# A change to a kernel

A Trainium2 kernel in raw Bass. Each change is traced through the code before it is run; then its result is given, and at the end why.

## The inputs

From the reference program:

~~~python
D_MODEL = 1024
BATCH = 1
SEQ = 512
DEPTH = 2
N_A = DEPTH // 2
N_B = DEPTH - N_A
POOL_WINDOWS = (2, 4, 8, 16)
N_POOL_GROUPS = len(POOL_WINDOWS)
GROUP_CH = D_MODEL // N_POOL_GROUPS
HEAD_DIM = 64
N_Q_HEADS = D_MODEL // HEAD_DIM
N_KV_HEADS = 4
Q_PER_KV = N_Q_HEADS // N_KV_HEADS
WINDOW = 128
BLOCK = 128
ROPE_THETA = 10000.0
ATTN_SCALE = 1.0 / math.sqrt(HEAD_DIM)
NEG_INF = -1e30
D_FF = 2816
CONV_WIDTH = 3
RMS_EPS = 1e-6
N_MIXERS = 2
N_A_LAYERS = (DEPTH + 1) // 2
N_B_LAYERS = DEPTH // 2
NORM_EPS = 1e-5
D_FF_2 = 4 * D_MODEL
N_MOD = 6
S5_WIDTH = D_MODEL
S5_GROUP = 16
S5_GROUPS = S5_WIDTH // S5_GROUP
S5_STATE = 64
S5_CHUNK = 128
S5_DT_MIN = 0.001
S5_DT_MAX = 0.1
M2_D_INNER = 2 * D_MODEL
M2_HEADDIM = 64
M2_HEADS = M2_D_INNER // M2_HEADDIM
M2_GROUPS = 4
M2_HPG = M2_HEADS // M2_GROUPS
M2_STATE = 128
M2_CONV = 4
M2_CHUNK = 128
M2_CONV_DIM = M2_D_INNER + 2 * M2_GROUPS * M2_STATE
M2_IN_DIM = M2_D_INNER + M2_CONV_DIM + M2_HEADS
M2_DT_MIN = 0.001
def setup_inputs(seed=0):
    out = dict(first_inputs(seed))
    for name, value in second_inputs(seed + 1).items():
        if name != "x":
            out[name + "_2"] = value
    return out
def setup_inputs(seed=0):
    import zlib
    import numpy as np
    out = dict(_drawn_inputs(seed))
    spreads = {}
    factors = {'ffn_conv_b': 3.481,
     'norm_mix_g_2': 5.718,
     'norm_mlp_g_2': 3.869,
     's5_lambda_re_2': 64.0,
     's5_lambda_im_2': 64.0,
     's5_log_dt_2': 64.0,
     's5_b_re_2': 64.0,
     's5_b_im_2': 64.0,
     's5_c_re_2': 64.0,
     's5_c_im_2': 64.0,
     's5_b_glu_2': 8.0,
     'm2_conv_b_2': 43.194,
     'm2_d_2': 52.16,
     'm2_norm_g_2': 25.917}
    for name, (base, spread) in spreads.items():
        noise = np.random.default_rng([zlib.crc32(name.encode()), seed]).standard_normal(out[name].shape)
        drawn = base * np.exp(spread * noise) if base else spread * noise
        out[name] = jnp.asarray(drawn.astype(out[name].dtype))
    for name, factor in factors.items():
        out[name] = (out[name] * factor).astype(out[name].dtype)
    return out
~~~

## The kernel

This version passes the check below. Parts that the changes do not touch are left out, as marked.

~~~python
from contextlib import ExitStack, contextmanager
import numpy as np
import concourse.bass as bass
from concourse import mybir
P = 128
T = 512
D = 1024
DC = D // P
FF = 2816
FC = FF // P
FH = FC // 2
MC = 4 * D // P
# ... lines 13 to 17 left out
NB = T // P
# ... lines 19 to 24 left out
PHASES = [
# ... lines 26 to 28 left out
    ("kproj", 1, TILE, None), ("vproj", 1, TILE, None),
    ("qproj", 4, TILE, None), ("oproj", 6, TILE, None),
# ... lines 31 to 40 left out
FIRST = {}
_n = 0
for _name, _tiles, _w, _e in PHASES:
    FIRST[_name] = _n
# ... lines 45 to 98 left out
    def after(self, k=1):
# ... lines 100 to 116 left out
def build(nc, weights, ada, c_row, vecs, consts, x_in, x_rows, pos_in, s5_b, s5_c, out):
    f32, f32r, i32 = mybir.dt.float32, mybir.dt.float32r, mybir.dt.int32
    ALU, ACT, AX = mybir.AluOpType, mybir.ActivationFunctionType, mybir.AxisListType
    ADD, SUB, MUL, MAX, POW = ALU.add, ALU.subtract, ALU.mult, ALU.max, ALU.pow
# ... lines 121 to 125 left out
    KB = 1024
# ... lines 127 to 136 left out
    tg, tv, gl = place("tg", 2 * T), place("tv", 2 * T), place("gl", 2 * T)
    sq, sqsum, rstd = place("sq", 2 * T), place("sqsum", T), place("rstd", T)
    vec, mod = place("vec", NV), place("mod", 2 * ADA)
    gain, rcol = place("gain", DC), place("rcol", NB)
    mod_at = place("mod_at", 2)
    ident, ones = place("ident", P), place("ones", P)
# ... lines 143 to 155 left out
    cosT, sinT = rstd, place("sin", T, offset=A0 + 54 * KB)
# ... lines 157 to 176 left out
    table5 = [place("table5", D, offset=A0 + 24 * KB), gl, tg, tv]
# ... lines 178 to 193 left out
    xdt, x_skip = place("xdt", T, offset=S0 + 8 * KB), place("x_skip", T, offset=S0 + 10 * KB)
# ... lines 195 to 199 left out
    lmat = [place("lmat", 2 * T, offset=A0 + 24 * KB), place("lmat_far", 2 * T, offset=F0)]
# ... lines 201 to 209 left out
    def near(i):
        return 0 if i < 3 * NB else 1
# ... lines 212 to 223 left out
    def per_head(t, i):
        grp, c = divmod(i, NB)
        o = c * 32 + 8 * grp
        return t[:, o:o + 8].rearrange("p (a o) -> p a o", o=1).broadcast_to([P, 8, 64])
    ps = nc.psum_tensor("ps", [P, 8 * T], f32).__enter__()
    def bank(b, cols=T, p0=0, p1=P, off=0):
        return ps[p0:p1, b * T + off:b * T + off + cols]
    NORM, SUMS = 4, 6
# ... lines 232 to 237 left out
    def spread(h):
        return bank(NORM + h, TH, off=h * TH)
# ... lines 240 to 258 left out
    LATE_BANKS = [b for u in ((FIRST["oproj"]) % 2, (FIRST["oproj"] + 1) % 2) for b in (2 * u, 2 * u + 1)]
    def keys(t, j, off=0):
# ... lines 261 to 273 left out
    def chunk(t, c, n=1):
        return t[:, c * T:(c + n) * T] if isinstance(c, int) else t[:, bass.ds(c * T, n * T)]
# ... lines 276 to 278 left out
    def sem(name):
        if name not in sems:
            sems[name] = nc.semaphore(name).__enter__()
        return sems[name]
# ... lines 283 to 292 left out
    w_hi_done, w_split, tile_done = sem("w_hi_done"), sem("w_split"), sem("tile_done")
# ... lines 294 to 305 left out
    def tile_at(g):
        return g + 4
# ... lines 308 to 310 left out
    def _(sp):
# ... lines 312 to 333 left out
        for name, tiles, width, _ in PHASES:
            if name == "s5_glu":
                sp.wait_ge(tile_done, tile_at(FIRST["s5_in"] - 1))
# ... lines 337 to 370 left out
            if name == "pool":
                sp.dma_start(vec[:, 0:gains], vecs[:, 0:gains]).then_inc(sem("ident_landed"), 16)
                sp.dma_start(ident[:, :], consts[:, 0:P]).then_inc(sem("ident_landed"), 16)
# ... lines 374 to 385 left out
    def _(pe):
# ... lines 387 to 401 left out
        def linear_tile(name, k_chunks, outs, src_hi, src_lo, ready, base):
# ... lines 403 to 422 left out
            last.then_inc(tile_done, 1)
# ... lines 424 to 455 left out
        def out_pair(name, k_chunks, outs, hi, lo, at):
            e = EMPTY[name]
            for h in range(2):
                for t in range(2):
                    u = (g.n + t) % 2
                    if h == 0:
                        pe.wait_ge(w_hi_done, 2 * (g.n + t) + 1)
                        pe.wait_ge(acc_free[e], fr[e].n - 1 + t)
                    else:
                        pe.wait_ge(half_free, C["half"].n + t + 1)
                    last = half_tile(t, h, (2 * u, 2 * u + 1), k_chunks, outs, hi, lo, None, at, False, None if h else 2 * (g.n + t + 1))
                    last.then_inc(tile_done if h else half_done, 1)
            C["half"].after(2)
            g.after(2)
            fr[e].after(2)
        def starts(name):
            before = EMPTY[order[order.index(name) - 1]]
            for k in ("act", "dve"):
                pe.wait_ge(acc_free[k], freed[k][name] - (k == before))
                assert fr[k].n == freed[k][name]
            return before
        def in_pair(names, outs, hi, lo, base, at, banks=None, late=None, by_rows=False):
            before = starts(names[0])
            for h in range(2):
                for t in range(2):
                    u, e = (g.n + t) % 2, EMPTY[names[t]]
                    rows = by_rows and (t, h) == (1, 0)
                    if h == 0:
                        pe.wait_ge(w_hi_done if rows else w_split, 2 * (g.n + t + 1) - rows)
                        if t and before:
                            pe.wait_ge(acc_free[before], freed[before][names[0]])
                        if e:
                            pe.wait_ge(acc_free[e], fr[e].now(1))
                            fr[e].after()
                    last = half_tile(t, h, banks[t] if banks else (2 * u, 2 * u + 1), DC, outs[t], hi, lo, (h_ready, base + h * DC), at, not rows,
                                     2 * (g.n + t + 1) if rows else None)
                    if h:
                        last.then_inc(tile_done, 1)
            g.after(2)
        def phase(name, k_chunks, outs, hi, lo, ready, base, then=None, first=0, last=0):
            e = EMPTY[name]
            before = EMPTY[order[order.index(name) - 1]]
            if not first:
                starts(name)
            tiles_left = TILES[name] - first - last
            if then:
                for s in range(tiles_left):
                    if s and before:
                        pe.wait_ge(acc_free[before], freed[before][name])
                    linear_tile(name, k_chunks, outs, hi, lo, ready, base)
                    then(s)
                return
            n, peel = divmod(tiles_left, 2)
            per = [(g, 2)] + ([(fr[e], 2)] if e else [])
            with rounds(pe, n, *per):
                for s in range(2):
                    if s and before:
                        pe.wait_ge(acc_free[before], freed[before][name])
                    linear_tile(name, k_chunks, outs, hi, lo, ready, base)
            if peel:
                linear_tile(name, k_chunks, outs, hi, lo, ready, base)
        def norm_sum(h=None):
            pe.wait_ge(sq_added, ADDS[C["sum"].n])
            for b in range(NB)[blocks(h)]:
                last = nc.tensor.matmul(bank(SUMS, 1, off=b), sqsum[:, b * P:(b + 1) * P], ones[:, 0:1], start=True, stop=True)
            last.then_inc(norm_sum_done, 1)
            C["sum"].after()
        def norm_spread(h=None):
            pe.wait_ge(rstd_ready, C["spread"].after())
            for b in range(NB)[blocks(h)]:
                last = nc.tensor.matmul(bank(NORM + (h or 0), P, off=b * P), rcol[:, b:b + 1].broadcast_to([P, P]), ident[:, :],
                                        start=True, stop=True)
            last.then_inc(rstd_spread, 1)
        def start_sum(name, c):
            b0, col = START_SUM[name]
            pe.wait_ge(sem("start_act"), START_STEP[f"{name}_sq{c}"])
            nc.tensor.matmul(bank(b0, TH, off=col), ones[:, :], sq[:, c % 4 * TH:(c % 4 + 1) * TH], start=(c == 0),
                             stop=(c == DC - 1)).then_inc(sem("start_pe") if c < DC - 1 else norm_sum_done, 1)
        def start_col(name, n):
            b0, col = START_COL[name]
            h = int(name[1])
            pe.wait_ge(std_done, n)
            for b in range(2):
                last = nc.tensor.matmul(bank(b0, 1, off=col + b), rstd[0:1, h * TH + b * P:h * TH + (b + 1) * P], ident[0:1, 0:1], start=True, stop=True)
            last.then_inc(sem("start_pe"), 1)
        def batch_sum(name, second):
            b0, col = START_SUM[name]
            pe.wait_ge(sem("start_act"), START_STEP[f"{name}_sq{4 * second + 3}"])
            for i in range(4):
                last = nc.tensor.matmul(bank(b0, TH, 32 * i, 32 * i + 32, off=col), ones[:, 0:32], sq[:, i * TH:(i + 1) * TH], start=not second, stop=bool(second))
            last.then_inc(norm_sum_done if second else sem("start_pe"), 1)
        def batch_col(name):
            b0, col = START_COL[name]
            pe.wait_ge(sem("start_act"), START_STEP[f"{name}_part"])
            for b in range(2):
                last = nc.tensor.matmul(bank(b0, 1, off=col + b), rstd[:, TH + b * P:TH + (b + 1) * P], ones[:, 0:1], start=True, stop=True)
            last.then_inc(sem("start_pe"), 1)
        sum_of, spread_of = [lambda: norm_sum(0), lambda: norm_sum(1)], [lambda: norm_spread(0), lambda: norm_spread(1)]
        def mix_batch(name, src, n=4, late=False, more=True):
            pe.wait_ge(sem("start_act"), START_STEP[f"{name}_sq{n + 3 if late else n - 1}"])
            for i in range(n):
                last = nc.tensor.matmul(bank(BATCH, TH, 32 * i, 32 * i + 32), ones[:, 0:32], src[:, i * TH:(i + 1) * TH], start=not late, stop=(not more or late or i == 3))
            last.then_inc(sem("start_pe"), 1)
        def mix_chunks(name, src, *chunks, first=False, stop=False):
            h = int(name[1])
            for c in chunks:
                pe.wait_ge(sem("start_act"), START_STEP[f"{name}_sq{c}"])
                for b in range(2):
                    o = c % 4 * TH + b * P
                    last = nc.tensor.matmul(bank(SUMS, 1, off=2 * h + b), src[:, o:o + P], ones[:, 0:1], start=(first and c == chunks[0] and b == 0), stop=(stop and c == DC - 1 and b == 1))
            return last
        def mix_col(name, last=True):
            h = int(name[1])
            pe.wait_ge(sem("start_act"), START_STEP[f"{name}_part"])
            for b in range(2):
                o = PART[name] + b * P
                ins = nc.tensor.matmul(bank(SUMS, 1, off=2 * h + b), rstd[:, o:o + P], ones[:, 0:1], start=False, stop=(last and b == 1))
            if last:
                ins.then_inc(norm_sum_done, 1)
        def second_norm():
            mix_batch("s0", gl, more=False)
            kept_busy(1, 5, 0)
            mix_chunks("s0", gl, 4, first=True)
            kept_busy(1, 5, 0)
            mix_chunks("s0", gl, 5)
            kept_busy(3, 5, 0)
            mix_col("s0", last=False)
            kept_busy(2, 5, 0)
            mix_chunks("s0", gl, 6, 7, stop=True).then_inc(norm_sum_done, 1)
            kept_busy(1)
            spread_of[0]()
            sum_of[1]()
            kept_busy(6)
        def mixer_root():
            mix_batch("s1", gl, 3, late=True)
            mix_chunks("s1", gl, 7, first=True)
            mix_col("s1")
            kept_busy(1, 0, TH)
            spread_of[1]()
            kept_busy(6, 0, TH)
# ... lines 596 to 619 left out
        def transposed5(s):
# ... lines 621 to 629 left out
            for part, plane in enumerate((gl, sq)):
                for j in range(DC):
                    last = nc.tensor.transpose(bank((6, 4)[part] + j // 4, P, off=(j % 4) * P), plane[:, j * P:(j + 1) * P], ident[:, :])
# ... lines 633 to 657 left out
        def mixed(grp, h, parts=(0, 1)):
# ... lines 659 to 671 left out
            if m:
                last.then_inc(tile_done if h else sem("start_pe"), 1)
# ... lines 674 to 696 left out
        starts("kproj")
# ... lines 698 to 704 left out
        def value_block(h, k):
            hi, lo = KV_IN[h]
            w0 = ((g.n + 1) % 2) * TILE + k * 256
            for n in (2 * h, 2 * h + 1):
                t0, dst = k * T + n * P, bank(n % 2, 256, off=256 * h)
                nc.tensor.matmul(dst, hi[:, t0:t0 + P], w_hi[:, w0:w0 + 256], start=(k == 0), stop=False)
                nc.tensor.matmul(dst, hi[:, t0:t0 + P], w_lo[:, w0:w0 + 256], start=False, stop=False)
                last = nc.tensor.matmul(dst, lo[:, t0:t0 + P], w_hi[:, w0:w0 + 256], start=False, stop=(k == DC - 1))
# ... lines 713 to 736 left out
        pe.wait_ge(acc_free["dve"], freed["dve"]["kproj"])
# ... lines 738 to 753 left out
        key_block(1, 7).then_inc(tile_done, 1)
        value_block(1, 6)
        value_block(1, 7).then_inc(tile_done, 1)
        stream_batch(1, 1)
        g.after(2)
        def scores(j):
# ... lines 760 to 772 left out
            for b in range(2):
                nc.tensor.matmul(as3(bank(b0 + b), 2)[:, :, lo:], unit_r[:, :],
                                 band_r[:, lo:].rearrange("p (o k) -> p o k", o=1).broadcast_to([P, 2, 2 * P - lo]), start=True, stop=False)
            for hh in range(4):
                h = 4 * gkv + hh
                p0, c0, k0 = 64 * (h % 2), (h // 2) * T + n * P, gkv * (P + T) + n * P
                last = nc.tensor.matmul(bank(b0 + hh % 2, 2 * P - lo, off=256 * (hh // 2) + lo), q[p0:p0 + 64, c0:c0 + P],
                                        kdup[p0:p0 + 64, k0 + lo:k0 + 256], start=False, stop=(hh >= 2))
            last.then_inc(sem("s_done"), 1)
        starts("qproj")
        def query_part(t, m, at={}):
# ... lines 784 to 793 left out
            last.then_inc(tile_done if m else sem("even_done"), 1)
        def turned(j):
# ... lines 796 to 798 left out
            for kb_ in range(0 if UNIT[j][0] else 1, 2):
                for hh in range(4):
                    o = (j % 2) * 1024 + hh * 256 + kb_ * P
                    last = nc.tensor.transpose(bank(turned_bank(j) + kb_, P, off=hh * P), s_sb[:, o:o + P], ident[:, :])
# ... lines 803 to 827 left out
        def early_part(p, lo, hi):
# ... lines 829 to 835 left out
            if m and hi == DC:
                last.then_inc(tile_done if t < 2 else sem("oproj_half"), 1)
# ... lines 838 to 869 left out
        for i, t in enumerate(LATE):
# ... lines 871 to 875 left out
            last.then_inc(tile_done, 1)
# ... lines 877 to 879 left out
        def feature5(m):
# ... lines 881 to 885 left out
            if m % 2 == 0:
                last.then_inc(sem("even_done"), 1)
            else:
                last.then_inc(tile_done, 1)
# ... lines 890 to 903 left out
        def kernels5(j):
# ... lines 905 to 915 left out
            for i in range(4):
                rows = slice(32 * i, 32 * i + 32)
                last = nc.tensor.matmul(bank(2 + (j + 1) % 2, 32, 32 * i, 32 * i + 32), skip[rows, 32 * j:32 * j + 32], ident[rows, rows],
# ... lines 919 to 982 left out
        glu_low(4, 5, 6, 7).then_inc(tile_done, 1)
# ... lines 984 to 999 left out
        def rows_turned(s):
# ... lines 1001 to 1003 left out
            for k_, row in enumerate((acs_row, dt_row)):
                for c in range(NB):
                    last = nc.tensor.transpose(bank(6, 32, off=k_ * P + c * 32), row[:, c * P:(c + 1) * P], ident[0:32, 0:32])
# ... lines 1007 to 1019 left out
        last.then_inc(tile_done, 1)
        def xblk(ch, c):
            return xbc[:, ch * T + c * P:ch * T + (c + 1) * P]
        def differences(i, a):
            pe.wait_ge(sem(f"acs_row{a}"), 16 * (i + 1))
            if a:
                pe.wait_ge(sem("below"), 2 * i + 1)
            else:
                pe.wait_ge(sem(f"acs_col{i % 2}"), 16 * (i // 2 + 1))
                if i in (0, 3 * NB):
                    pe.wait_ge(sem("const18"), 48 if i == 0 else 64)
                if i:
                    pe.wait_ge(sem("below"), 2 * i)
            nc.tensor.matmul(bank(6), cols18[i % 2][:, :], rows18[near(i)][:, a * T:(a + 1) * T],
                             start=True, stop=True).then_inc(sem(f"diff{a}"), 1)
        def unit_front(i):
            grp, c = divmod(i, NB)
            if c == 0:
                pe.wait_ge(sem("xbc_done"), 3 + 8 + 4 * (grp + 1))
            if i:
                pe.wait_ge(sem("xdt_done"), i)
                pe.wait_ge(sem("bc_copied"), i)
            else:
                pe.wait_ge(sem("m2_act"), M2_STEP["cdec_done"])
                pe.wait_ge(sem("m2_act"), M2_STEP["rows_copied"])
            for q_ in range(4):
                last = nc.tensor.transpose(bank(5, P, off=q_ * P), xblk(4 * grp + q_, c), ident[:, :])
            last.then_inc(sem("xt_psum"), 1)
            nc.tensor.transpose(bank(7, P), xblk(16 + grp, c), ident[:, :])
            nc.tensor.matmul(bank(7, P, off=P), xblk(16 + grp, c), xblk(20 + grp, c), start=True, stop=True).then_inc(sem("bc_psum"), 1)
            differences(i, 0)
        def z_part(i, part):
            grp, c = divmod(i, NB)
            u = (g.n + part) % 2
            if part == 0 and i:
                pe.wait_ge(sem("zt_done"), i)
            for k in range(4):
                if c == 0 and k % 2 == 0:
                    pe.wait_ge(w_split, 2 * (g.n + part) + k // 2 + 1)
                kk, o = 4 * part + k, u * TILE + k * T
                tok = slice(kk * T + c * P, kk * T + (c + 1) * P)
                nc.tensor.matmul(bank(4), h_hi[:, tok], w_hi[:, o:o + T], start=(kk == 0), stop=False)
                nc.tensor.matmul(bank(4), h_hi[:, tok], w_lo[:, o:o + T], start=False, stop=False)
                last = nc.tensor.matmul(bank(4), h_lo[:, tok], w_hi[:, o:o + T], start=False, stop=(kk == DC - 1))
            if c == NB - 1:
                last.then_inc(tile_done, 1)
            elif part:
                last.then_inc(sem("z_psum"), 1)
        def off_product(i):
            grp, c = divmod(i, NB)
            pe.wait_ge(sem("prev_done"), 3 * grp + c)
            if i == 1:
                pe.wait_ge(acc_free["dve"], freed["dve"]["m2_z"])
            nc.tensor.matmul(bank(1), xblk(20 + grp, c), prev[:, :], start=True, stop=True).then_inc(sem("off_psum"), 1)
        def unit_prepare(i):
            unit_front(i)
            z_part(i, 0)
            differences(i, 1)
            if i % NB:
                off_product(i)
            z_part(i, 1)
            if i % NB == NB - 1:
                g.after(2)
        def unit_outputs(i):
            grp, c = divmod(i, NB)
            if i:
                pe.wait_ge(sem("gated"), i)
            pe.wait_ge(sem("xdt_done"), i + 1)
            pe.wait_ge(sem("m_a"), i + 1)
            for q_ in range(4):
                if q_ == 2:
                    pe.wait_ge(sem("m_b"), i + 1)
                for hh in (2 * q_, 2 * q_ + 1):
                    last = nc.tensor.matmul(bank(0, 64, off=hh * 64), lmat[near(i)][:, hh * P:(hh + 1) * P], xdt[:, hh * 64:(hh + 1) * 64],
                                            start=True, stop=True)
            last.then_inc(sem("y_psum"), 1)
            if c < NB - 1:
                pe.wait_ge(sem("xdtd_done"), 3 * grp + c + 1)
                pe.wait_ge(sem("bc_copied"), i + 1)
                if states_before(i):
                    pe.wait_ge(sem("prev_done"), states_before(i))
                nc.tensor.matmul(bank(2), b_tok, xdtd[:, :], start=True, stop=True).then_inc(sem("st_psum"), 1)
        def unit_back(i):
            pe.wait_ge(sem("ydiag_done"), i + 1)
            if i:
                pe.wait_ge(sem("yn_done"), i)
            for q_ in range(4):
                last = nc.tensor.transpose(bank(3, P, off=q_ * P), y_tok[:, q_ * P:(q_ + 1) * P], ident[:, :])
            last.then_inc(sem("back_psum"), 1)
        unit_prepare(0)
        for k_ in ("act", "dve"):
            pe.wait_ge(acc_free[k_], freed[k_]["m2_z"] - (k_ == "dve"))
        for i in range(UNITS2 - 1):
            unit_outputs(i)
            unit_prepare(i + 1)
            unit_back(i)
        unit_outputs(UNITS2 - 1)
        starts("m2_out")
        def out_part(t, b, ks):
            u = (g.n + t) % 2
            for k in ks:
                if k % 4 == 0:
                    pe.wait_ge(sem("y_lo"), k + 4)
                if k % 8 == 0:
                    pe.wait_ge(w_split, 2 * (g.n + t) + k // 8 + 1)
                last = products(bank(b), u * TILE + k * P, chunk(a_hi, k), chunk(a_lo, k), k == 0, k == ZC - 1)
            return last
        out_part(0, 5, range(8))
        unit_back(UNITS2 - 1)
        out_part(0, 5, range(8, 12))
        pe.wait_ge(sem("prev_done"), 12)
        b1 = 2 * ((g.n + 1) % 2)
        if b1 == 0:
            pe.wait_ge(sem("gated"), UNITS2)
        out_part(1, b1, range(4))
        out_part(0, 5, range(12, ZC)).then_inc(tile_done, 1)
        out_part(1, b1, range(4, ZC)).then_inc(tile_done, 1)
        g.after(2)
        fr["dve"].after(2)
        phase("m2_out", ZC, 1, a_hi, a_lo, sem("y_lo"), 0, first=2, last=2)
        out_pair("m2_out", ZC, 1, a_hi, a_lo, SINGLE_OUT)
        mlp(1)
        def last_sum():
            pe.wait_ge(sq_added, ADDS[C["sum"].n])
            for b in (2, 3):
                nc.tensor.matmul(bank(SUMS, 1, off=b), sqsum[:, b * P:(b + 1) * P], ones[:, 0:1], start=(b == 2), stop=False)
            kept_busy(2)
            pe.wait_ge(sq_ready, ADDS[C["sum"].n] + 1)
            for b in (2, 3):
                last = nc.tensor.matmul(bank(SUMS, 1, off=b), halved(sq, 1, 1)[:, (b - 2) * P:(b - 1) * P], ones[:, 0:1], start=False, stop=(b == 3))
            last.then_inc(norm_sum_done, 1)
            C["sum"].after()
        last_sum()
        kept_busy(1)
        spread_of[1]()
    @block.scalar
    def _(act):
        g, split = Count(), Count()
        C = {k: Count() for k in ("norm", "sq", "x", "hf", "hp", "half", "conv", "prod", "qraw", "land0", "land1")}
        C["free_dve"] = Count(2)
        def split_hi(parts=(0, 1)):
            if split.n >= total:
                return
            u = split.n % 2
            if 0 in parts:
                act.wait_ge(raw_landed[u], C[f"land{u}"].after(16))
                if split.n >= 2:
                    act.wait_ge(tile_done, split.now() + 2)
# ... lines 1168 to 1172 left out
        def tiles(name, body, *counts, splits="first", then=None, first=0, last=0):
            def step():
                if splits == "first":
                    split_hi()
                act.wait_ge(tile_done, tile_at(g.now()))
# ... lines 1178 to 1201 left out
        def norm_std(eps, h=None, scale=1.0, sums=SUMS, off=0):
            act.wait_ge(norm_sum_done, C["norm"].after())
            b = blocks(h)
            nc.scalar.activation(rcol[:, b], bank(sums, b.stop - b.start, off=off + b.start), ACT.Sqrt, bias=eps, scale=scale).then_inc(std_done, 1)
# ... lines 1206 to 1340 left out
        for b in range(NB):
# ... lines 1342 to 1344 left out
            start_step(f"std{b}", nc.scalar.activation(rcol[:, b:b + 1], tok_ss[:, b:b + 1], ACT.Sqrt, bias=EPS_A, scale=1.0 / D))
# ... lines 1346 to 1360 left out
        def mixed_copy(grp):
            act.wait_ge(tile_done, grp + 1)
# ... lines 1363 to 1371 left out
        def batch_std(name):
# ... lines 1373 to 1377 left out
            nc.scalar.activation(rcol[:, 2:4], bank(b0, 2, off=col), ACT.Sqrt, bias=EPS_A, scale=D / 32.0).then_inc(std_done, 1)
# ... lines 1379 to 1422 left out
        def rope_sines(s):
            if s == 5:
                act.wait_ge(sem("angles"), 1)
                nc.scalar.activation(cosT[:, :], sinT[:, :], ACT.Sin, scale=0.5).then_inc(sem("half_sin"), 1)
                nc.scalar.activation(chunk(tv, 1), sinT[:, :], ACT.Sin).then_inc(sem("full_sin"), 1)
        def ffn(layer):
            wcol, bcol = 3 * 2 * FC * layer, 2 * FC * layer
            hidden = Count()
            def conv_glu(u):
                j = hidden.now()
                for m, t in ((0, tg), (1, tv)):
# ... lines 1434 to 1447 left out
            def squares(u):
                act.wait_ge(acc_free["dve"], C["free_dve"].after())
                square(chunk(f, out_chunk.now()), chunk(sq, (u + FIRST[f"ffn{layer}_out_b"]) % 2))
# ... lines 1451 to 1518 left out
        act.wait_ge(tile_done, tile_at(g.n))
# ... lines 1520 to 1526 left out
        act.wait_ge(tile_done, tile_at(g.n))
        act.wait_ge(rstd_ready, C["norm"].n)
        for n in range(NB):
            ins = nc.scalar.activation(v_tok[:, (n + 1) * 256:(n + 2) * 256], bank(n % 2, 256, off=256 * (n // 2)), ACT.Identity, scale=rcol[:, n:n + 1])
# ... lines 1531 to 1535 left out
        nc.scalar.activation(unit_r[:, :], ident[:, :], ACT.Copy)
        nc.scalar.activation(band_r[:, :], masks[:, 256:512], ACT.Copy).then_inc(sem("band_set"), 1)
        def exps(j):
# ... lines 1539 to 1544 left out
            for hh in range(4):
                o = (j % 2) * 1024 + hh * 256 + lo
                nc.scalar.activation(s_sb[:, o:o + 256 - lo], bank(b0 + hh // 2, 256 - lo, off=256 * (hh % 2) + lo), ACT.Exp, scale=0.125,
                                     bias=mx[:, b + 4 + hh:b + 5 + hh], accum_out=mx[:, b + 12 + hh:b + 13 + hh])
            nc.scalar.activation(mx[:, b + 16:b + 20], mx[:, b + 8:b + 12], ACT.Exp).then_inc(sem("exp_done"), 1)
        def query_raw(t, m):
            if m:
                act.wait_ge(tile_done, tile_at(g.n + t))
            else:
                act.wait_ge(sem("even_done"), t + 1)
# ... lines 1555 to 1580 left out
        def take_late(i):
            act.wait_ge(tile_done, tile_at(g.n + 2 + i))
# ... lines 1583 to 1609 left out
        for j in range(EARLY, UNITS):
# ... lines 1611 to 1617 left out
            if done is not None:
                if done < 2:
                    act.wait_ge(tile_done, tile_at(g.n + done))
# ... lines 1621 to 1660 left out
        def decays5(j):
            if j >= 2:
                act.wait_ge(sem("scanned"), 2 * (j - 1))
            row = sv(S5_ROWS["decay"])[:, 4 * j:4 * j + 4].rearrange("p (a o) -> p a o", o=1).broadcast_to([P, 4, P - 1])
            nc.scalar.activation(as3(decay5[j % 2][:, :], 4)[:, :, 1:], row, ACT.Copy).then_inc(sem("decay_set"), 1)
        def feature5(m):
            if m % 2 == 0 and m >= 4:
                act.wait_ge(sem("even_done"), EVEN5 + m // 2 - 1)
            else:
                act.wait_ge(tile_done, tile_at(g.n))
# ... lines 1671 to 1711 left out
        def glu(u, first=None):
            j, b = oc.now(), 2 * u if first is None else first
            nc.scalar.activation(chunk(tg, u), bank(b), ACT.Identity, bias=v("b_glu", j)).then_inc(sem("glu_pre"), 1)
            nc.scalar.activation(chunk(tv, u), bank(b + 1), ACT.Sigmoid, bias=v("b_glu", j + DC)).then_inc(sem("glu_pre"), 1)
            act.wait_ge(acc_free["dve"], xw.after())
            square(chunk(x, j), chunk(sq, (u + FIRST["s5_glu"]) % 2))
            oc.after()
        act.wait_ge(tile_done, tile_at(g.n))
# ... lines 1720 to 1724 left out
        def gate_half(t, h):
            u, j = (g.n + t) % 2, 6 + t
            if h:
                act.wait_ge(tile_done, tile_at(g.n + t))
# ... lines 1729 to 1731 left out
            nc.scalar.activation(halved(tv, u, h), bank(2 * u + 1, TH, off=h * TH), ACT.Sigmoid, bias=v("b_glu", j + DC)).then_inc(sem("glu_pre"), 1)
# ... lines 1733 to 1737 left out
        def mlp(layer):
            ar = Count(4 * FH + 2 * MH * layer)
            rsq = Count(2 * MH * layer)
            def relu(u):
                act.wait_ge(a_ready, ar.now(2))
                nc.scalar.activation(chunk(tg, u), bank(2 * u), ACT.Relu)
                nc.scalar.activation(chunk(tv, u), bank(2 * u + 1), ACT.Relu).then_inc(acc_free["act"], 1)
                for t in (tg, tv):
# ... lines 1746 to 1752 left out
            def squares(u):
                act.wait_ge(acc_free["dve"], xw.after())
                square(chunk(x, oc.now()), chunk(sq, (u + FIRST[f"mlp{layer}_out_b"]) % 2))
# ... lines 1756 to 1776 left out
        act.wait_ge(tile_done, tile_at(g.n))
# ... lines 1778 to 1782 left out
        def conv_silu(u):
            act.wait_ge(sem("xbc_done"), xd.now(2))
            for m, t in ((0, tg), (1, tv)):
# ... lines 1786 to 1791 left out
            nc.scalar.activation(chunk(xbc, xc.now() + 1), chunk(tv, u), ACT.Silu).then_inc(sem("xbc_done"), 1)
# ... lines 1793 to 1818 left out
        def last_taps():
            act.wait_ge(tile_done, tile_at(g.now()))
# ... lines 1821 to 1835 left out
        def below(i, a):
# ... lines 1837 to 1839 left out
            lm = lmat[near(i)][:, a * T:(a + 1) * T]
            nc.scalar.activation(lm, bank(6), ACT.Relu, scale=-1.0).then_inc(sem("below"), 1)
        def decays(i, a, made=False):
            if not made:
                below(i, a)
            lm = lmat[near(i)][:, a * T:(a + 1) * T]
            act.wait_ge(sem("below"), 2 * i + a + 1)
            nc.scalar.activation(lm, lm, ACT.Exp, scale=-1.0).then_inc(sem("exps"), 1)
        def gate_tanh(i):
# ... lines 1849 to 1851 left out
            else:
                act.wait_ge(tile_done, tile_at(FIRST["m2_z"] + 2 * grp + 1))
# ... lines 1854 to 1900 left out
        def squares(u):
            act.wait_ge(acc_free["dve"], xw.after())
            square(chunk(x, oc.now()), chunk(sq, (u + FIRST["m2_out"]) % 2))
# ... lines 1904 to 1908 left out
    def _(dve):
# ... lines 1910 to 1960 left out
        def rstd_of(h=None):
            dve.wait_ge(std_done, C["norm"].after())
            nc.vector.reciprocal(rcol[:, blocks(h)], rcol[:, blocks(h)]).then_inc(rstd_ready, 1)
# ... lines 1964 to 2069 left out
        def evacuated(t, h):
            if h:
                dve.wait_ge(tile_done, tile_at(g.n + t))
# ... lines 2073 to 2075 left out
        def norm_x(gains, dst_hi, dst_lo, shift=None, halves=False, at=None):
            two = lambda ap: as3(ap, 2) if halves else ap
            rs = as3(bank(NORM, 3 * T), 2)[:, :, 0:TH] if halves else bank(NORM)
# ... lines 2079 to 2096 left out
        def post_norm(gain_name, col):
            norm_rstd()
            steps = []
            for c in range(DC + 1):
                if c < DC:
                    steps.append(mark(nc.vector.scalar_tensor_tensor(
                        chunk(f, c), chunk(f, c), v(gain_name, col + c), bank(NORM), MUL, MUL)))
# ... lines 2104 to 2107 left out
        for b in range(NB):
            dve.wait_ge(sem("start_act"), START_STEP[f"std{b}"])
            dve.wait_ge(dve_step, mark(nc.vector.reciprocal(rcol[:, b:b + 1], rcol[:, b:b + 1])))
            ins = nc.vector.tensor_scalar(band_tok[b][:, :], band[:, 0:4 * BW], rcol[:, b:b + 1], None, MUL)
            if b == 0:
                dve.wait_ge(dve_step, mark(ins))
                ins = nc.vector.tensor_scalar(as3(band_tok[0][:, :], 4)[:, :, 0:16], as3(band[:, 4 * BW:], 4), rcol[:, 0:1], None, MUL)
# ... lines 2115 to 2135 left out
        def start_rstd(name):
# ... lines 2137 to 2140 left out
            nc.vector.reciprocal(rcol[:, 2 * h:2 * h + 2], bank(b0, 2, off=col)).then_inc(rstd_ready, 1)
        def batch_rstd():
            dve.wait_ge(std_done, C["norm"].after())
            nc.vector.reciprocal(rcol[:, 2:4], rcol[:, 2:4]).then_inc(rstd_ready, 1)
# ... lines 2145 to 2239 left out
        def rope_angles():
            dve.wait_ge(sem("tables_landed"), 32)
            chain(nc.vector.tensor_copy(cosT[:, :], posi[:, :]))
            chain(nc.vector.tensor_scalar(sinT[:, :], cosT[:, :], v("inv_freq"), None, MUL))
            chain(nc.vector.tensor_scalar(cosT[:, :], sinT[:, :], float(1 / (2 * np.pi)), MAGIC, MUL, ADD))
            chain(nc.vector.tensor_scalar(cosT[:, :], cosT[:, :], MAGIC, None, SUB))
            for part in (TWO_PI_A, TWO_PI_B, TWO_PI_C):
                chain(nc.vector.scalar_tensor_tensor(sinT[:, :], cosT[:, :], -float(part), sinT[:, :], MUL, ADD))
# ... lines 2248 to 2257 left out
        def complex5(n, raw, p_row, q_row, ops, prod, cross, re_done, planes, part=None):
            wide = lambda row: sv(row).rearrange("p (a o) -> p a o", o=1).broadcast_to([P, 32, 16])
# ... lines 2260 to 2281 left out
        def early5(n, piece):
            raw, rows, ops = (b_c, (CR[0], CI[0]), (SUB, ADD)) if n == 0 else (c_c, (RE[n - 1], NIM[n - 1]), (ADD, SUB))
            p_, q_ = (sv(row).rearrange("p (a o) -> p a o", o=1).broadcast_to([P, 32, 16]) for row in rows)
# ... lines 2285 to 2306 left out
        def late5(k):
# ... lines 2308 to 2311 left out
            complex5(n, b_again, CR[k], CI[k], (SUB, ADD), tg, tv, n, planes)
        def turns5(j):
# ... lines 2314 to 2317 left out
            tok = vs("tok", 0, P).rearrange("p (o t) -> p o t", o=1).broadcast_to([P, 4, P])
            phi = sv(S5_ROWS["turn"])[:, 4 * j:4 * j + 4].rearrange("p (a o) -> p a o", o=1).broadcast_to([P, 4, P])
# ... lines 2320 to 2336 left out
        def ffn(layer):
            wcol = 3 * 2 * FC * layer
            hidden = Count()
            def conv_glu(u, end=None):
                j = hidden.now()
                for s in (1, 2):
                    for m, t in ((0, tg), (1, tv)):
# ... lines 2344 to 2356 left out
                else:
# ... lines 2358 to 2360 left out
                    nc.vector.tensor_tensor(chunk(gl, u), chunk(gl, u), chunk(tv, u), MUL).then_inc(prod_done, 1)
                dve.wait_ge(a_hi_done, C["a_hi"].after())
                nc.vector.tensor_tensor(chunk(a_lo, slot.now()), chunk(gl, u), chunk(a_hi, slot.now()).bitcast(f32),
                                        SUB).then_inc(a_ready, 1)
                if end is not None:
                    split_lo((1,))
                hidden.after()
                slot.after()
            def nothing(u):
                pass
            out_chunk = Count()
            def add_out(u):
                dve.wait_ge(tile_done, tile_at(g.now()))
                d = chunk(f, out_chunk.now())
                nc.vector.tensor_tensor(d, d, bank(2 * u), ADD).then_inc(acc_free["dve"], 1)
                out_chunk.after()
            for half in "ab":
                slot = Count()
                tiles(f"ffn{layer}_in_{half}", conv_glu, (hidden, 1), (slot, 1), (C["conv"], 2), (C["step"], 2), (C["a_hi"], 1),
                      ada="in_" + half, splits="inside",
                      ada_last=not (layer and half == "a"), final=lambda u: conv_glu(u, (FH * (2 * layer + "ab".index(half) + 1), freed["dve"][f"ffn{layer}_in_{half}"] + FH)))
                if half == "a":
                    if layer == 0:
                        angles5()
                    else:
                        dve.wait_ge(a_ready, 2 * FH * layer + FH)
                        chain(nc.vector.memset(gl[:, :], 0.0))
                        nc.vector.memset(sq[:, :], 0.0).then_inc(sem("late_zero"), 1)
                        dve.wait_ge(sem("late_zero"), 1)
                        dve.wait_ge(sem("b_landed"), 32)
                        late5(1)
                        ada_product()
                    tiles(f"ffn{layer}_out_a", nothing, ada=ADA_OUT[layer], then=fold5 if layer else None)
                    if layer == 0:
                        rope_angles()
                else:
                    dve.wait_ge(acc_free["act"], freed["act"][f"ffn{layer}_in_b"])
                    if layer:
                        dve.wait_ge(a_ready, 2 * FH * layer + 2 * FH)
                        turns5(0)
                        turns5(1)
                    tiles(f"ffn{layer}_out_b", add_out, (out_chunk, 1), splits="last", then=more_turns5 if layer else constants5, last=2)
            def add_half(t, h):
                free, u = evacuated(t, h)
                d = halved(f, 6 + t, h)
                nc.vector.tensor_tensor(d, d, bank(2 * u, TH, off=h * TH), ADD).then_inc(free, 1)
            post = lambda c: v("ffn_post", 8 * layer + c)
            if layer:
                second_norm(add_half, post, lambda c: gain[:, c:c + 1], h_hi, h_lo, lambda c: mod[:, c:c + 1], (sem("tab_stored2"), sem("tab_stored3")))
            else:
                stream_norm(add_half, post)
        dve.wait_ge(sem("cond_ready"), 1)
        ffn(0)
        def query_lo(*chunks):
            for c in chunks:
                low_part(chunk(h_lo, c), chunk(x, c), v("mix_pre", 8 + c), chunk(h_hi, c))
        query_lo(0, 1, 2, 3, 4)
        dve.wait_ge(sem("half_sin"), 1)
        chain(nc.vector.tensor_tensor(cosT[:, :], cosT[:, :], cosT[:, :], MUL))
        chain(nc.vector.tensor_scalar(cosT[:, :], cosT[:, :], -2.0, 1.0, MUL, ADD))
        split_lo()
        query_lo(5, 6)
        rstd_of()
        query_lo(7)
        rstd_on_all()
        dve.wait_ge(sem("full_sin"), 1)
        mark(nc.vector.tensor_tensor(cosT[:, :], cosT[:, :], bank(NORM), MUL))
        nc.vector.scalar_tensor_tensor(sinT[:, :], chunk(tv, 1), v("rope_sign"), bank(NORM), MUL, MUL).then_inc(sem("angles"), 1)
        dve.wait_ge(sem("angles"), 2)
        def rope(b, m, dst):
            dve.wait_ge(sem("qraw"), C["qraw"].after())
            nc.vector.tensor_tensor(chunk(tv, m), bank(b), cosT[:, :], MUL)
            nc.vector.tensor_tensor(chunk(gl, m), chunk(gl, m), sinT[:, :], MUL).then_inc(sem("rope_parts"), 1)
            dve.wait_ge(sem("rope_parts"), C["qraw"].now())
            nc.vector.tensor_tensor(dst, chunk(tv, m), chunk(gl, m), ADD).then_inc(sem("rope_done"), 1)
        def query_rope(p):
            rope(6 + p % 2, p % 2, chunk(q, p))
        rope(2, 0, chunk(sq, 0))
        rope(3, 1, chunk(sq, 1))
        g.after()
        split_lo()
        g.after()
        query_rope(0)
        query_rope(1)
        dve.wait_ge(sem("b_landed"), 16)
        for piece in range(4):
            early5(0, piece)
        def soften(j):
            n, gkv = UNIT[j]
            m4 = lambda k: mx[:, (j % 2) * 24 + 4 * k:(j % 2) * 24 + 4 * k + 4]
            sinks4 = vs("sinks", 4 * gkv, 4 * gkv + 4)
            dve.wait_ge(sem("s_done"), j + 1)
            chain(nc.vector.tensor_reduce(m4(0), keys(ps, j, score_bank(j) * T), AX.X, MAX))
            chain(nc.vector.scalar_tensor_tensor(m4(0), m4(0), 0.125, sinks4, MUL, MAX))
            chain(nc.vector.tensor_scalar(m4(1), m4(0), -1.0, None, MUL))
            nc.vector.tensor_tensor(m4(2), sinks4, m4(1), ADD).then_inc(sem("nm_ready"), 1)
        def weigh(j):
            m4 = lambda k: mx[:, (j % 2) * 24 + 4 * k:(j % 2) * 24 + 4 * k + 4]
            dve.wait_ge(sem("exp_done"), j + 1)
            chain(nc.vector.tensor_tensor(m4(3), m4(3), m4(4), ADD))
            chain(nc.vector.reciprocal(m4(5), m4(3)))
            p = keys(s_sb, j, (j % 2) * 1024)
            rec = m4(5).rearrange("p (a o) -> p a o", o=1).broadcast_to([P, 4, 256 if UNIT[j][0] else P])
            nc.vector.tensor_tensor(p, p, rec, MUL).then_inc(sem("p_ready"), 1)
        def output_lo(j):
            dve.wait_ge(sem("o_hi"), {HELD: HELD, HELD + 1: HELD + 1}.get(j, j + HELD + 2 if j < HELD else j + HELD) + 1)
            src = held(j) if j < HELD else as3(bank(output_bank(j), 256), 2)
            nc.vector.tensor_tensor(head_block(h_lo, j), src, head_block(h_hi, j).bitcast(f32), SUB).then_inc(sem("o_split"), 1)
        dve.wait_ge(sem("c_landed"), 16)
        soften(0)
        for s in range(3, 8):
            query_rope(s - 1)
            split_lo(((s - 1) % 2,))
            early5(*PLANE_PIECES[2 * s - 6])
            weigh(s - 3)
            early5(*PLANE_PIECES[2 * s - 5])
            soften(s - 2)
        query_rope(7)
        g.after(4)
        output_lo(HELD)
        weigh(EARLY)
        output_lo(HELD + 1)
        soften(EARLY + 1)
        for j in range(HELD):
            output_lo(j)
        split_lo((1,))
        soften(EARLY + 2)
        for j in range(EARLY, UNITS):
            if j + 1 < UNITS:
                weigh(j + 1)
            if j + 3 < UNITS:
                soften(j + 3)
            if j < UNITS - 1:
                output_lo(j)
            if 8 <= j < 14:
                early5(*PLANE_PIECES[j + 2])
            if j in (8, 9, 10, 11, 12, 13):
                split_lo((0,) if j in (8, 10, 12) else (1,))
        rstd_of(0)
        output_lo(UNITS - 1)
        def nothing(u):
            pass
        post = lambda c: v("mix_post", 8 + c)
        pre = lambda c: v("ffn_pre", 8 + c)
        rstd_on_all()
# ... lines 2506 to 2532 left out
        def on_both(t):
            return t.rearrange("p (h i c) -> p h i c", h=1, i=4).broadcast_to([P, 2, 4, P])
        def turn_in(j):
# ... lines 2536 to 2544 left out
            nc.vector.tensor_tensor(blocks4(tv), on_both(sin), both, MUL).then_inc(sem("rot_in"), 1)
        def join_in(j):
            v = v5[j % 3]
            dve.wait_ge(sem("rot_in"), j + 1)
            nc.vector.tensor_tensor(v[:, 0:T], v[:, 0:T], tv[:, T:2 * T], ADD).then_inc(sem("v_ready"), 1)
            nc.vector.tensor_tensor(v[:, T:2 * T], v[:, T:2 * T], tv[:, 0:T], SUB).then_inc(sem("v_ready"), 1)
# ... lines 2551 to 2602 left out
        def glu(u):
            dve.wait_ge(sem("glu_pre"), gp_.after(2))
            chain(nc.vector.tensor_tensor(chunk(tg, u), chunk(tg, u), chunk(tv, u), MUL))
# ... lines 2606 to 2610 left out
        def glu_half(t, h):
            free, u = evacuated(t, h)
            dve.wait_ge(sem("glu_pre"), gp_.after(2))
            chain(nc.vector.tensor_tensor(halved(gl, u, h), halved(gl, u, h), halved(tv, u, h), MUL))
# ... lines 2615 to 2617 left out
        def mlp(layer):
            fa = Count(freed["act"][f"mlp{layer}_in_a"])
            def squared(u):
                dve.wait_ge(acc_free["act"], fa.after())
                for t in (tg, tv):
                    nc.vector.tensor_tensor(chunk(t, u), chunk(t, u), chunk(t, u), MUL).then_inc(sem("relu_sq"), 1)
                for t in (tg, tv):
# ... lines 2625 to 2627 left out
            def residual(u):
                dve.wait_ge(tile_done, tile_at(g.now()))
# ... lines 2630 to 2647 left out
            else:
# ... lines 2649 to 2661 left out
                for c, n in ((0, 4), (4, 2), (6, 2)):
                    on_all = spread(1).rearrange("p (o t) -> p o t", o=1).broadcast_to([P, n, TH])
# ... lines 2664 to 2682 left out
        def conv4(u):
            for s in (1, 2, 3):
                for m, t in ((0, tg), (1, tv)):
# ... lines 2686 to 2698 left out
        def softplus(s):
# ... lines 2700 to 2711 left out
            else:
# ... lines 2713 to 2716 left out
                for c in range(NB):
                    o = slice(c * P, (c + 1) * P)
                    chain(nc.vector.tensor_tensor_scan(acs_row[:, o], one_col[0:32, :].broadcast_to([32, P]), dt_z[:, o], 0.0, MUL, ADD))
                for c in range(NB):
                    ins = nc.vector.tensor_scalar(alast[0:32, c * 32:(c + 1) * 32], ident[0:32, 0:32], acs_row[:, (c + 1) * P - 1:(c + 1) * P], None, MUL)
# ... lines 2722 to 2747 left out
        def head_skip(i):
            o = 8 * (i // NB)
            return vs("m2_d", o, o + 8).rearrange("p (a o) -> p a o", o=1).broadcast_to([P, 8, 64])
        def token_x(i):
# ... lines 2752 to 2755 left out
            nc.vector.tensor_tensor(as3(xdt[:, :], 8), as3(bank(5), 8), per_head(dt_t, i), MUL).then_inc(sem("xdt_done"), 1)
        def weights(i, a):
            dve.wait_ge(sem("exps"), 2 * i + a + 1)
            dve.wait_ge(sem("m2_pool"), cb_masked(i))
            l4 = as3(lmat[near(i)][:, a * T:(a + 1) * T], 4)
            cb4 = cbm.rearrange("p (o t) -> p o t", o=1).broadcast_to([P, 4, P])
# ... lines 2762 to 2823 left out
        def residual(u, b=None):
            dve.wait_ge(tile_done, tile_at(g.now()))
# ... lines 2826 to 2840 left out
    def _(gp):
# ... lines 2842 to 2895 left out
        def ffn(layer):
            def product(s, load, made=False):
# ... lines 2898 to 2900 left out
                if not made:
                    gp.tensor_tensor(chunk(gl, u), chunk(gl, u), chunk(tv, u), MUL).then_inc(prod_done, 1)
                if load:
                    ada_load()
            for half in "ab":
                first = FIRST[f"ffn{layer}_in_{half}"]
# ... lines 2907 to 2926 left out
        gp.wait_ge(acc_free["dve"], freed["dve"]["kproj"])
# ... lines 2928 to 2930 left out
        gp.wait_ge(tile_done, tile_at(FIRST["vproj"]))
# ... lines 2932 to 2969 left out
        for i in range(4):
            rows = slice(32 * i, 32 * i + 32)
            unit = ident[rows, rows].rearrange("p (j b) -> p j b", j=1).broadcast_to([32, DC, 32])
            weight = vs("s5_d", 0, DC)[rows].rearrange("p (j b) -> p j b", b=1).broadcast_to([32, DC, 32])
# ... lines 2974 to 2991 left out
        def load_rows(i, a):
            grp, c = divmod(i, NB)
            src = acs_dram.rearrange("(g a h) t -> g a h t", g=4, a=2)[grp, :, 4 * a:4 * a + 4, c * P:(c + 1) * P]
            gp.dma_start(as3(rows18[near(i)][0:2, a * T:(a + 1) * T], 4), src).then_inc(sem(f"acs_row{a}"), 16)
# ... lines 2996 to 3003 left out
        def state_weights(i):
# ... lines 3005 to 3007 left out
            gp.tensor_tensor(as3(xdtd[:, :], 8), as3(xdt[:, :], 8), per_head(decay, i), MUL).then_inc(sem("xdtd_done"), 1)
# ... lines 3009 to 3073 left out
        for half in range(2):
# ... lines 3075 to 3083 left out
        for half in range(2):
# ... lines 3085 to 3104 left out
        for half in range(2):
# ... lines 3106 to 3111 left out
def pack_vecs(i):
# ... lines 3113 to 3126 left out
    put("m2_d", np.broadcast_to(i["m2_d_2"][0][None], (P, NH2)))
    put("dt_bias", i["m2_dt_bias_2"][0][:, None])
    put("a_log", i["m2_a_log_2"][0][:, None])
    put("sinks", np.broadcast_to(i["sinks"][0].reshape(4, 2, 2).transpose(0, 2, 1).reshape(1, 16), (P, 16)))
# ... lines 3131 to 3133 left out
    put("tok", np.broadcast_to(np.arange(1, P + 1, dtype=np.float32)[None], (P, P)))
    return o
def shape_constants():
# ... lines 3137 to 3147 left out
    return np.concatenate([np.eye(P), np.broadcast_to(edge.reshape(1, -1), (P, 64))] + masks + [upper, head_sel, np.ones((P, P))]
                          + means + [a[:, 0:16] for a in early], axis=1).astype(np.float32)
def arrays(inputs):
# ... lines 3151 to 3156 left out
    return {
        "weights": pack_weights(i), "ada": f(ada), "c_row": f(np.broadcast_to(i["c_2"].reshape(1, D), (P, D))), "vecs": pack_vecs(i), "consts": shape_constants(),
        "x_in": f(i["x"][0].T.reshape(DC, P, T).transpose(1, 0, 2).reshape(P, DC * T)),
        "x_rows": f(i["x"][0]),
        "pos_in": f(np.broadcast_to(i["positions"][0][None], (P, T)).astype(np.int32)),
# ... lines 3162 to 3175 left out
~~~

## The check

Each version is built for the chip and then run in the instruction-level simulator with its race detector on. The run must end, and the outputs must be finite and agree with the reference within bounds. A version can fail by a data race, a semaphore race, a deadlock, NaN or inf, wrong values, a read of memory that it has not written, or a refusal by the build. The simulator fills memory that was never written with NaN and refuses most reads of bytes that still belong to an earlier tile. The race detector takes semaphore waits and drains, with what follows from them, as order. Queue order serves between TensorE's matmuls and transposes, except in the row-tile case below; on another engine it does not order a compute instruction's write after an earlier compute instruction's read, whatever the distance. It also counts as data races, when nothing orders them, two engines on one PSUM bank and 32-partition quadrant, reads included; two matmuls from different row tiles of one tiling mode into one bank and quadrant; and two Pool instructions in which different Q7 cores both read or both write the same 16 partitions, the cores being counted from each operand's start partition. A wait on an engine's compute instruction covers its earlier compute instructions. Most reads of SBUF or PSUM bytes last written under another tensor's name are refused, padding included.

## Change 1, to the kernel above

~~~diff
--- before.py
+++ after.py
@@ -2428,13 +2428,18 @@
         nc.vector.scalar_tensor_tensor(sinT[:, :], chunk(tv, 1), v("rope_sign"), bank(NORM), MUL, MUL).then_inc(sem("angles"), 1)
         dve.wait_ge(sem("angles"), 2)
         def rope(b, m, dst):
+            nc.vector.tensor_tensor(chunk(tv, m), bank(b), cosT[:, :], MUL)
             dve.wait_ge(sem("qraw"), C["qraw"].after())
-            nc.vector.tensor_tensor(chunk(tv, m), bank(b), cosT[:, :], MUL)
             nc.vector.tensor_tensor(chunk(gl, m), chunk(gl, m), sinT[:, :], MUL).then_inc(sem("rope_parts"), 1)
             dve.wait_ge(sem("rope_parts"), C["qraw"].now())
             nc.vector.tensor_tensor(dst, chunk(tv, m), chunk(gl, m), ADD).then_inc(sem("rope_done"), 1)
         def query_rope(p):
+            if p % 2:
+                dve.wait_ge(tile_done, tile_at(FIRST["qproj"] + p // 2))
+            else:
+                dve.wait_ge(sem("even_done"), p // 2 + 1)
             rope(6 + p % 2, p % 2, chunk(q, p))
+        dve.wait_ge(tile_done, tile_at(FIRST["kproj"]))
         rope(2, 0, chunk(sq, 0))
         rope(3, 1, chunk(sq, 1))
         g.after()
~~~

### Trace

1. Diff, in order. (a) In `rope(b, m, dst)` the VectorE product of `bank(b)` and `cosT` into `chunk(tv, m)` moves ahead of `dve.wait_ge(sem("qraw"), C["qraw"].after())`. (b) `query_rope(p)` gains a wait: odd p on `tile_done` at `tile_at(FIRST["qproj"] + p // 2)`, even p on `even_done` at `p // 2 + 1`. Banks are 6 and 7. (c) A `tile_done` wait at `tile_at(FIRST["kproj"])` precedes the two key ropes on banks 2 and 3. No shape, dtype or increment changes.

2. Do the new waits cover the matmuls that write the banks? For the keys, `key_block(1, 7).then_inc(tile_done, 1)` is the last key matmul, and `tile_at(g)` returns g + 4. That value is the one ScalarE uses too, in `act.wait_ge(tile_done, tile_at(g.n))`. For queries, `last.then_inc(tile_done if m else sem("even_done"), 1)` gives one `even_done` per even chunk. p=0 needs 1, p=2 needs 2, p=6 needs 4. p=1 needs tile FIRST["qproj"], p=3 the next, p=7 the fourth of the four tiles. So TensorE's writes precede the moved read.

3. Can a new wait hang? The targets are events that ScalarE also awaits: `act.wait_ge(tile_done, tile_at(g.n))` for the keys, and in `query_raw` `act.wait_ge(tile_done, tile_at(g.n + t))` for m=1 and `act.wait_ge(sem("even_done"), t + 1)` for m=0. The old `qraw` wait was reached only after those, so VectorE now demands nothing that the old chain did not already demand. The counts only rise, and a wait for at least a smaller value stays true.

4. Is overwriting `chunk(tv, m)` earlier a hazard against VectorE's own previous reads? Key rope m=0 reads tv chunk 0 in its final ADD. Key rope m=1 then waits on `rope_parts` 2, an increment of a later VectorE instruction, which covers that ADD. `query_rope(0)` may write chunk 0. `query_rope(1)` writes chunk 1 after `query_rope(0)` waited `rope_parts` 3, covering the ADD of key rope m=1. The first write of chunk 1 follows `dve.wait_ge(sem("angles"), 2)`, which covers the `sinT` product that read it. In the middle, p=4 writes chunk 0 after p=3's wait on `rope_parts`, which covers p=2's ADD. These close.

5. Are `cosT` and the tv bytes ready for the first key rope? `cosT` is last written by the marked product with `bank(NORM)`, and the following instruction increments `angles`. The wait for 2 covers both. ScalarE's `full_sin` write of `chunk(tv, 1)` is also awaited. Closed.

6. What else did the `qraw` wait order? `rope` multiplies `chunk(gl, m)` by `sinT`, and VectorE writes no gl beforehand in this stage, so the raw, partner-ordered values come from ScalarE. `query_raw(t, m)` waits for the projection chunk in PSUM, and `qraw` reports it done. The body of `query_raw` at 1555 onward, and the key copy at 1520 to 1526, are left out. Yet the waits on the matmul and the name point to a copy from the same accumulator, since no other printed place holds the raw projection.

7. Run p=0. TensorE finishes the even chunk in bank 6 and raises `even_done` to 1. ScalarE's `query_raw(0, 0)` passes its wait and reads bank 6 into gl chunk 0. VectorE's new wait passes on the same value 1, and `tensor_tensor(chunk(tv, 0), bank(6), cosT)` reads all four quadrants of bank 6. Before, `qraw` put the VectorE read behind ScalarE's. Now `qraw` is awaited only after the VectorE read has issued. No printed wait makes ScalarE await that read first. For the reverse order ScalarE could not wait on `rope_parts` or a later VectorE step: `rope_parts` itself follows `qraw` of the same trip, so that would hang.

8. Does read against read matter? The Trainium skill's PSUM page says that ScalarE and VectorE in one bank and quadrant collide, reads included, with wrong data for colliding readers. The check counts it too. The key ropes meet it first: both engines wait on kproj's `tile_done`, and no order is printed between VectorE reading bank 2 and then 3 and ScalarE taking its raw copies. p=1 repeats it on bank 7, p=7 likewise.

9. Is the moved operand itself legal? One input is in PSUM and the other in SBUF, and the output is in SBUF. The instruction is unchanged, so the build has no new ground to refuse.

10. Weighing: the values would be right by arithmetic, the new waits are reachable, and the tv reuse is covered. What remains is that ScalarE's raw copy and VectorE's cosine product read one PSUM bank with no order between them, first on bank 2 or 3 in the key ropes. The only reservation is the unprinted body of the copies. The forecast is a data race by PSUM bank conflict.

Verdict before the run: it fails with a data race (chance of passing: 4 in 100).

### Result

The version failed with a data race.

~~~text
PsumBankConflict: PSUM bank conflict (core 0): DVE READ(ps) and the earlier Activation READ(ps) both use PSUM bank 2, partitions 0-31, and nothing orders them: the earlier instruction is Activation instruction #327 and engine DVE is only synchronized with Activation instructions through #325.
Prior Instruction I-11777 : ACT Activation out=[dt.float32@gl_60_set+32768:[[1024, 32], [1, 512]]] in=[dt.float32@ps_set+1024:[[4096, 32], [1, 512]], 0, 1, 0] func=ActivationFunctionType.Copy 
Current Instruction I-15376 : DVE TensorTensor wait:S[tile_done]>=43 out=[dt.float32@tv_59_set:[[1024, 128], [1, 512]]] in=[dt.float32@ps_set+1024:[[4096, 128], [1, 512]], dt.float32@rstd_63_set:[[512, 128], [1, 512]]] op=AluOpType.mult 
~~~

## Why change 1 failed

Another version passed the same check. Against the failing version:

~~~diff
--- before.py
+++ after.py
@@ -523,8 +523,7 @@
         def norm_spread(h=None):
             pe.wait_ge(rstd_ready, C["spread"].after())
             for b in range(NB)[blocks(h)]:
-                last = nc.tensor.matmul(bank(NORM + (h or 0), P, off=b * P), rcol[:, b:b + 1].broadcast_to([P, P]), ident[:, :],
-                                        start=True, stop=True)
+                last = nc.tensor.transpose(bank(NORM + (h or 0), P, off=b * P), rcol[:, b:b + 1].broadcast_to([P, P]), ident[:, :])
             last.then_inc(rstd_spread, 1)
         def start_sum(name, c):
             b0, col = START_SUM[name]
@@ -1090,8 +1089,10 @@
                 if q_ == 2:
                     pe.wait_ge(sem("m_b"), i + 1)
                 for hh in (2 * q_, 2 * q_ + 1):
-                    last = nc.tensor.matmul(bank(0, 64, off=hh * 64), lmat[near(i)][:, hh * P:(hh + 1) * P], xdt[:, hh * 64:(hh + 1) * 64],
-                                            start=True, stop=True)
+                    for half in range(2):
+                        t0 = hh * P + 64 * half
+                        last = nc.tensor.matmul(bank(0, 64, 64 * half, 64 * half + 64, off=hh * 64), lmat[near(i)][:, t0:t0 + 64],
+                                                xdt[:, hh * 64:(hh + 1) * 64], start=True, stop=True)
             last.then_inc(sem("y_psum"), 1)
             if c < NB - 1:
                 pe.wait_ge(sem("xdtd_done"), 3 * grp + c + 1)
@@ -2428,18 +2429,13 @@
         nc.vector.scalar_tensor_tensor(sinT[:, :], chunk(tv, 1), v("rope_sign"), bank(NORM), MUL, MUL).then_inc(sem("angles"), 1)
         dve.wait_ge(sem("angles"), 2)
         def rope(b, m, dst):
+            dve.wait_ge(sem("qraw"), C["qraw"].after())
             nc.vector.tensor_tensor(chunk(tv, m), bank(b), cosT[:, :], MUL)
-            dve.wait_ge(sem("qraw"), C["qraw"].after())
             nc.vector.tensor_tensor(chunk(gl, m), chunk(gl, m), sinT[:, :], MUL).then_inc(sem("rope_parts"), 1)
             dve.wait_ge(sem("rope_parts"), C["qraw"].now())
             nc.vector.tensor_tensor(dst, chunk(tv, m), chunk(gl, m), ADD).then_inc(sem("rope_done"), 1)
         def query_rope(p):
-            if p % 2:
-                dve.wait_ge(tile_done, tile_at(FIRST["qproj"] + p // 2))
-            else:
-                dve.wait_ge(sem("even_done"), p // 2 + 1)
             rope(6 + p % 2, p % 2, chunk(q, p))
-        dve.wait_ge(tile_done, tile_at(FIRST["kproj"]))
         rope(2, 0, chunk(sq, 0))
         rope(3, 1, chunk(sq, 1))
         g.after()
~~~

In `rope`, the failing version puts `nc.vector.tensor_tensor(chunk(tv, m), bank(b), cosT[:, :], MUL)` before `dve.wait_ge(sem("qraw"), C["qraw"].after())`. VectorE then reaches that product behind only `dve.wait_ge(tile_done, tile_at(FIRST["kproj"]))`, printed in the message as `S[tile_done]>=43`. That wait orders it after TensorE's key matmuls, not after ScalarE's raw copy.

For the first key rope, I-15376 reads bank 2 over 128 partitions. I-11777, a ScalarE `Copy`, reads bank 2 on partitions 0-31 into `gl`. VectorE is synchronized with ScalarE only through #325, while the copy is #327. The deciding rule, stated by the check, the message and the PSUM page alike, is that two engines may not touch one bank and quadrant unordered, two reads included.

The repair moves the `qraw` wait back above the product, so the raw copy finishes first; the dropped `tile_done` and `even_done` waits are then implied through ScalarE. This cures the fault. The passing version also differs in `norm_spread`, which writes banks from `NORM` = 4 on, and in the products of `unit_outputs`, which write bank 0; neither orders ScalarE's copy against VectorE's read of bank 2.

A chip would be harmed when the reads overlap: the page measures ScalarE-read with VectorE-read as `PSUM_COLLISION`, with mostly wrong data for colliding readers. Here nothing orders the two reads, so they can overlap. This kernel was not run on a chip.

The trace in hindsight. The forecast was right. Step 7 decided it: the new waits cover the matmul, but the VectorE read no longer follows ScalarE's. Step 8 named the first place, the key ropes, and bank 2 is what the message prints. 

Step 6 inferred the raw copy, whose lines are left out, from the printed waits and the name, and step 10 kept that reservation. The message settles it for the keys: a `Copy` of 32 partitions from `ps_set+1024` into `gl`. The query copies remain inferred. Step 3's claim of no hang and step 4's tv reuse rest on printed lines; the run stopped at the conflict and does not test what comes later. The repeats on banks 6 and 7 were not run, and the passing version's order removes them too.

To carry over. When a VectorE read of PSUM is moved above a wait on ScalarE's progress and given a wait on the matmul instead, check whether ScalarE also reads that bank and quadrant: the lost wait may have kept two readers apart.
